# A change to a kernel

A Trainium2 kernel in raw Bass. Each change is traced through the code before it is run; then its result is given, and at the end why.

## The inputs

From the reference program:

~~~python
D_MODEL = 1024
BATCH = 1
SEQ = 512
DEPTH = 1
HEAD_DIM = 64
N_HEADS_A = 4
N_HEADS_C = 4
N_HEADS_D = 4
CONV_CH = 4 * HEAD_DIM
CONV_K = 3
MIX_WIDTH = (N_HEADS_A + N_HEADS_C + N_HEADS_D) * HEAD_DIM + CONV_CH
N_GROUPS = MIX_WIDTH // HEAD_DIM
BLOCK = 128
CMP_LEN = 32
CMP_STRIDE = 16
CMP_HIDDEN = 256
SEL_BLOCK = 64
N_SELECT = 16
NSA_WINDOW = 512
N_NSA_BRANCH = 3
DILATED_CONFIGS = ((128, 1), (512, 4), (2048, 16))
D_FF = -(-(8 * D_MODEL) // (3 * 256)) * 256
A_COLS = N_HEADS_A * HEAD_DIM + 6 * HEAD_DIM + N_NSA_BRANCH * N_HEADS_A
IN_COLS = A_COLS + 3 * CONV_CH + 3 * N_HEADS_C * HEAD_DIM + 3 * N_HEADS_D * HEAD_DIM
NEG_INF = -1e30
FORCE_SCORE = 1e6
RMS_EPS = 1e-6
DEPTH_2 = 4
N_MIXERS = 4
N_A = (DEPTH_2 + 3) // 4
N_B = (DEPTH_2 + 2) // 4
N_C = (DEPTH_2 + 1) // 4
N_D = DEPTH_2 // 4
A_HEADS = 4
A_DV = D_MODEL // A_HEADS
A_DK = A_DV // 2
A_CHUNK = 64
A_IN = 2 * A_HEADS * A_DK + 2 * A_HEADS * A_DV + 2 * A_HEADS
B_HEAD_DIM = 64
B_WINDOW = 128
def setup_inputs(seed=0):
    out = dict(first_inputs(seed))
    for name, value in second_inputs(seed + 1).items():
        if name != "x":
            out[name + "_2"] = value
    return out
def setup_inputs(seed=0):
    import zlib
    import numpy as np
    out = dict(_drawn_inputs(seed))
    spreads = {}
    factors = {'g_q_nsa': 8.0,
     'g_k_cmp': 8.0,
     'g_k_slc': 8.0,
     'g_k_win': 8.0,
     'pe_k_cmp': 6.171,
     'g_q_dil': 8.0,
     'g_k_dil': 6.82,
     'g_out': 3.294,
     'g_ffn': 4.542,
     'ada_b_2': 5.364,
     'mlstm_norm_2': 64.0,
     'swa_sinks_2': 8.0,
     'hgrn_lower_bounds_2': 5.836,
     'hgrn_norm_2': 8.0,
     'diff_norm_2': 31.824}
    for name, (base, spread) in spreads.items():
        noise = np.random.default_rng([zlib.crc32(name.encode()), seed]).standard_normal(out[name].shape)
        drawn = base * np.exp(spread * noise) if base else spread * noise
        out[name] = jnp.asarray(drawn.astype(out[name].dtype))
    for name, factor in factors.items():
        out[name] = (out[name] * factor).astype(out[name].dtype)
    return out
~~~

## The kernel

This version passes the check below. Parts that the changes do not touch are left out, as marked.

~~~python
from collections import namedtuple
from contextlib import ExitStack, contextmanager
import numpy as np
import concourse.bass as bass
import concourse.mybir as mybir
F32 = mybir.dt.float32
F32R = mybir.dt.float32r
I32 = mybir.dt.int32
ACT = mybir.ActivationFunctionType
ALU = mybir.AluOpType
AX_X = mybir.AxisListType.X
P = 128
S = 512
D = 1024
DT = D // P
HD = 64
FF = 2816
FT = FF // P
TT = S // P
SLOT = 8 * P
RING = 4
# ... lines 22 to 24 left out
CMP_LEN, CMP_STRIDE = 32, 16
NCMP = (S - CMP_LEN) // CMP_STRIDE + 1
NSA_HEADS = 4
# ... lines 28 to 34 left out
SCALE = HD ** -0.5
# ... lines 36 to 53 left out
VALUES_AND_BLOCKS = "vbbvbbvbbvbb"
TILE_ORDER = {1: SWA_ORDER, 3: DIFF_ORDER}
ROPE_PARTNER = [*range(8, 16), *range(8), *range(16, 32)]
IN_PROJ = {"first": (FIRST_TILES, FIRST_VALUES), 0: (MLSTM_TILES, MLSTM_VALUES), 1: (SWA_TILES, SWA_VALUES),
# ... lines 58 to 65 left out
    for step in HG_STEPS:
        for hd, lv in step:
# ... lines 68 to 81 left out
    at = 0
    for name, width in [("g_mix", 8), ("g_ffn", 8), ("g_out", 8), ("g_q_nsa", 1), ("g_k_slc", 1), ("g_k_win", 1),
                        ("g_k_cmp", 1), ("g_q_dil", 1), ("g_k_dil", 1), ("conv_w", 6), ("pe", 32), ("gate_w", 96),
                        ("b_gate", 12), ("w2", 256), ("ada_b", 192), ("ln_g", 64), ("ln_b", 64),
                        ("mlstm_gw", 64), ("mlstm_b", 2), ("mlstm_norm", 8), ("sinks", 16), ("lower", 32),
                        ("hgrn_norm", 8), ("diff_norm", 1), ("diff_lambda", 256)]:
# ... lines 88 to 92 left out
LAYER_CONST = 1024
BIG_CONST = 3 * S
def constants():
    p, f = np.arange(P)[:, None], np.arange(P)[None, :]
    u = np.arange(S)[None, :]
    ident = (p == f).astype(np.float32)
# ... lines 99 to 102 left out
    mult = (dist <= 128).astype(int) + (dist % 4 == 0) + (dist % 16 == 0)
    logmult = np.where((dist >= 0) & (mult > 0), np.log(np.maximum(mult, 1)) / SCALE, NEG)
    big = np.concatenate([dist, causal, logmult], 1).astype(np.float32)
# ... lines 106 to 120 left out
    inv = np.zeros((P, 1), np.float32)
# ... lines 122 to 125 left out
    for at in (2, 4):
# ... lines 127 to 132 left out
    return kept, big, layer
PARTS_SPLIT = 3 * DT + FT
# ... lines 135 to 141 stand in the diff
    return sum(len(IN_PROJ[p][0]) + len(IN_PROJ[p][1]) + 2 * DT + 2 * FT for p in parts)
class Counts(dict):
    def __missing__(self, key):
        return 0
    def add(self, **more):
        for key, by in more.items():
            self[key] = self[key] + by
# ... lines 149 to 155 left out
def wait(eng, semaphore, value):
    if not isinstance(value, int) or value > 0:
        eng.wait_ge(semaphore, value)
def stream_length(parts):
    n = 0
    for part in parts:
        tiles, values = IN_PROJ[part]
        n += len(tiles) + len(values) + n_gates(part) + (8 if part == "first" else 0) + DT + 2 * FT + 3 * DT
    return n
def program(nc, xT, wstream, ada, cond, cols, kept, bigc, layerc, pos, yT, parts):
    slots_total = stream_length(parts)
    ctx = ExitStack()
    with ctx:
        base = 16512
        top = [0]
        def place(name, shape, dt, at=None):
            size = int(np.prod(shape[1:]))
            if at is None:
                at = top[0]
                top[0] += -(-size // 8) * 8
            return nc.alloc_sbuf_tensor_at(name, shape, dt, offset=base + 4 * at)
        x = place("x", [P, DT, S], F32)
        h_at = top[0]
        h_hi = place("h_hi", [P, DT, S], F32R)
        h_lo = place("h_lo", [P, DT, S], F32R)
        big = top[0]
# ... lines 182 to 191 left out
        lc = place("layer_const", [P, LAYER_CONST], F32)
        ada_part = place("ada_part", [P, 8], F32)
        mod = [place(f"mod{r}", [P, 48], F32) for r in range(2)]
        small = place("small", [P, 160], F32)
        ln_cols = place("ln_cols", [P, 4, 8], F32)
        ln_small = place("ln_small", [P, 6, TT], F32)
# ... lines 198 to 203 left out
        proj = place("proj", [P, 24, S], F32, big)
        first_v = place("first_v", [P, TT, S], F32, big + 19 * S)
        v_slc = place("v_slc", [P, TT, 2, HD], F32, big + 23 * S)
        v_win = place("v_win", [P, TT, 2, HD], F32, big + 8 * S)
        vcmp = place("vcmp", [32, 2, HD], F32, h_at + 4 * S)
# ... lines 209 to 219 stand in the diff
        blk_parts = place("blk_parts", [P, 2, 16, 2, 32], F32R, s1 + 1024)
# ... lines 221 to 230 left out
        ml_e = place("ml_e", [P, CWS], F32, big + 12288)
        ml_a = [place(f"ml_a{r}", [P, CWS], F32, big + 12288 + (1 + r) * CWS) for r in range(2)]
        ml_x = place("ml_x", [P, 4, S], F32, big + 12288 + 3 * CWS)
# ... lines 234 to 240 stand in the diff
        dil_keys = place("dil_keys", [P, 2, 2, S], F32, h_at + 12 * S)
# ... lines 242 to 257 left out
        bank = [ctx.enter_context(nc.psum_tensor(f"bank{b}", [P, S], F32)) for b in range(8)]
# ... lines 259 to 267 left out
        ident, ones, block64 = kept_at("ident"), kept_at("ones"), kept_at("block64")
# ... lines 269 to 272 left out
            return co[:, a + j:a + j + n]
# ... lines 274 to 282 stand in the diff
        df_sum = [small[:, 6 + 2 * r:8 + 2 * r] for r in range(3)]
        df_inv = [small[:, 12 + 2 * r:14 + 2 * r] for r in range(3)]
        inv_rms = small[:, 80:144]
        wide = rt
        ml_den = bank[NORM_SUMS[0]][:, 0:4 * TT]
        neg_sinks = small[:, 0:16]
# ... lines 289 to 296 left out
        names = ["const_loaded", "layer_const_loaded", "pos_loaded", "hi_done", "lo_done", "slot_used", "lin_free", "value_done",
                 "ada_used", "ada_mod", "cond_loaded", "cond_done", "sil_done", "part_hi", "part_lo", "n_sq", "n_sum",
# ... lines 299 to 305 stand in the diff
                 "rope_ang", "ml_gate", "ml_pre", "ml_log", "ml_rows", "ml_turn", "ml_w", "ml_ms", "ml_dd", "g_kept", "g_wide",
# ... lines 307 to 309 left out
        sm = namedtuple("Semaphores", names)(*[ctx.enter_context(nc.semaphore(name)) for name in names])
        raw_loaded = [ctx.enter_context(nc.semaphore(f"raw_loaded{r}")) for r in range(RING)]
# ... lines 312 to 359 stand in the diff
        def item(src, mat, scale, gain, out, mul=None):
            return dict(src=src, mat=mat, scale=scale, gain=gain, out=out, mul=mul)
# ... lines 362 to 403 left out
        def mod_col(layer, sub, kind, j, n=1):
# ... lines 405 to 408 left out
        H_SCALE, H_SHIFT, X_SCALE, X_SHIFT = range(4)
# ... lines 410 to 492 left out
        def _(pool):
# ... lines 494 to 533 left out
                def link(ins):
                    nonlocal steps
                    steps += 1
                    ins.then_inc(sm.conv_step, 1)
                    pool.wait_ge(sm.conv_step, steps)
# ... lines 539 to 556 left out
            for at, part in enumerate(parts):
                tiles, values = IN_PROJ[part]
                inputs = len(tiles) + len(values) + n_gates(part) + (8 if part == "first" else 0)
# ... lines 560 to 570 left out
                if part == 3:
                    for hd in range(8):
# ... lines 573 to 578 left out
                        nc.gpsimd.tensor_scalar(k, k, block64[:, 0:1], float(HD), ALU.mult,
                                                ALU.mult).then_inc(sm.df_keys, 1)
# ... lines 581 to 589 stand in the diff
                low_to(first_slot + inputs + LEAD)
# ... lines 591 to 597 left out
        def _(pe):
            n = Counts()
            mm, turn = nc.tensor.matmul, nc.tensor.transpose
# ... lines 601 to 709 left out
                def add(c, mt):
                    if c == 3:
                        n.add(ln=1)
                        pe.wait_ge(sm.ln_part, n["ln"])
                        mm(bank[5][:, :], ones, total[:, :], start=True, stop=True).then_inc(sm.ln_pivot, 1)
# ... lines 715 to 777 left out
            def out_spread(part, items, t):
                wait(pe, sm.g_out, n["gn"] + t - 1 if t >= 2 else 0)
                group_spread(part, items, t, bank[NORM_SPREAD[part][t % 2]])
            def normed_linear(part, items, summed):
                c, few = 0, len(items) == 4
                for t in range(len(items)):
# ... lines 784 to 793 left out
                    if few and t == 1:
# ... lines 795 to 834 stand in the diff
                    if step < len(DF_UNITS):
                        hd, i = DF_UNITS[step]
                        w = (i + 1) * P
                        for c in range(2):
                            wait(pe, sm.att_ready, a + 2 * step + c - 2 if 2 * step + c >= 3 else 0)
                            if i + c == 0:
                                pe.wait_ge(sm.df_keys, hd + 1)
                            mm(bank[1 + (2 * step + c) % 3][:, 0:w], proj[:, hd, i * P:(i + 1) * P],
# ... lines 843 to 849 stand in the diff
                        op.then_inc(sm.att_turned, 1)
                    if step >= 3:
                        u = step - 3
                        hd, i = DF_UNITS[u]
                        pe.wait_ge(sm.att_copied, a + u + 1)
                        wait(pe, sm.att_out, g + u - 1 if u >= 2 else 0)
# ... lines 856 to 867 left out
            def first_values():
# ... lines 869 to 921 left out
# ... lines 922 to 940 stand in the diff
                    e, q, k = hd % 2, half(4 + hd // 2, hd), half(15 + hd // 2, hd)
                    wait(pe, sm.st_arg, hd - 1)
# ... lines 943 to 954 left out
                def values(hd):
# ... lines 956 to 1094 left out
                residual_tiles(0, hid_hi, hid_lo, [8, 8, 6], sums, parts_from=n["part"])
                n.add(part=FT)
            pe.wait_ge(sm.const_loaded, 48)
            for at, part in enumerate(parts):
# ... lines 1099 to 1117 left out
                pe.wait_ge(sm.layer_const_loaded, 16 * n["lc"])
                pe.wait_ge(sm.lin_free, n["mt"])
                if part == "first":
                    first_mixer()
                elif part == 0:
# ... lines 1123 to 1129 stand in the diff
                    pe.wait_ge(sm.mix_ready, n["mix"] + 1)
# ... lines 1131 to 1136 left out
                residual_tiles(EARLY, h_hi, h_lo, [8], sum_squares if part == "first" else pivot(sums_out[0]))
# ... lines 1138 to 1143 left out
        def _(act):
            n = Counts()
            fn = nc.scalar.activation
            def link(ins):
                n.add(act_chain=1)
                ins.then_inc(sm.act_chain, 1)
                act.wait_ge(sm.act_chain, n["act_chain"])
# ... lines 1151 to 1253 left out
            def group_norms(part, items, late, last_out):
                c = 0
                for t in range(len(items)):
# ... lines 1257 to 1260 left out
                    if t == 0:
                        last_out()
                        group_squares(part, items, late)
# ... lines 1264 to 1287 stand in the diff
                    if step >= 2:
                        u = step - 2
                        w = (DF_UNITS[u][1] + 1) * P
                        act.wait_ge(sm.att_turned, a + u + 1)
                        wait(act, sm.att_pv, a + u - 1 if u >= 2 else 0)
                        fn(df_pt[u % 2][:, 0:w], bank[4 + u % 2][:, 0:w], ACT.Copy).then_inc(sm.att_copied, 1)
                    if step < len(DF_UNITS):
                        w, r = (DF_UNITS[step][1] + 1) * P, step % 3
                        for c in range(2):
                            act.wait_ge(sm.att_ready, a + 2 * step + c + 1)
                            p = df_p[r][:, c, 0:w]
                            fn(p, p, ACT.Exp, bias=df_min[r][:, c:c + 1], scale=-1.0,
                               accum_out=df_sum[r][:, c:c + 1]).then_inc(sm.att_exp, 1)
# ... lines 1301 to 1305 left out
            def first_projections():
# ... lines 1307 to 1326 left out
                fn(hid_pre[0:HD, 0, :], bank[4][0:HD, 0:32], ACT.Square).then_inc(sm.cmp_sq, 1)
# ... lines 1328 to 1335 stand in the diff
                    wait(act, sm.st_attn, hd - 1)
# ... lines 1337 to 1341 left out
                def logs(hd):
                    fn(st_e[hd % 2][:, :], st_e[hd % 2][:, :], ACT.Ln, bias=1.0).then_inc(sm.st_log, 1)
# ... lines 1344 to 1357 left out
                def between(step):
                    if step <= 10 and step % 2 == 0:
# ... lines 1360 to 1371 stand in the diff
                    act.wait_ge(sm.rope_ang, 2 * n["rt"] - 1 + f)
# ... lines 1373 to 1472 left out
            for at, part in enumerate(parts):
# ... lines 1474 to 1497 left out
                act.wait_ge(sm.lin_free, n["mt"])
                act.wait_ge(sm.layer_const_loaded, 16 * n["lc"])
                if part == "first":
                    first_mixer()
                    n.add(mix=1)
# ... lines 1503 to 1509 stand in the diff
                    diff_attention()
# ... lines 1511 to 1522 left out
                if part == "first":
                    k, mt = n["slot"], n["mt"]
                    def whole(c):
# ... lines 1526 to 1543 left out
        def _(dve):
            n = Counts()
            v = nc.vector
            def link(ins):
                n.add(dve_chain=1)
                ins.then_inc(sm.dve_chain, 1)
                dve.wait_ge(sm.dve_chain, n["dve_chain"])
# ... lines 1551 to 1609 left out
            def tile_done(slots):
                n.add(slot=slots)
                dve.wait_ge(sm.slot_used, n["slot"])
                n.add(mt=1)
                return bank[(n["mt"] - 1) % 4]
# ... lines 1615 to 1620 left out
            def keep(tiles, values, between=lambda t: None, order=None):
                for t in range(tiles):
                    if order:
                        rope(order[t], tile_done(1))
                    else:
# ... lines 1626 to 1635 stand in the diff
                        between(tiles + t)
                dve.wait_ge(sm.lin_free, n["mt"])
            def add_residual(slots):
                for m in range(DT):
                    b = tile_done(slots)
                    v.tensor_tensor(x[:, m, :], b[:, :], x[:, m, :], ALU.add).then_inc(sm.lin_free, 1)
                dve.wait_ge(sm.lin_free, n["mt"])
# ... lines 1643 to 1724 left out
            def group_norms(part, items, before=lambda t: None):
                few = len(items) == 4
                for t in range(1, len(items)):
                    before(t)
                    if t == (3 if few else 4):
                        group_inverse(part, items, 1)
# ... lines 1731 to 1771 stand in the diff
                    if step < len(DF_UNITS):
                        w, r = (DF_UNITS[step][1] + 1) * P, step % 3
                        for c in range(2):
                            dve.wait_ge(sm.att_scores, a + 2 * step + c + 1)
                            wait(dve, sm.att_turned, a + step - 2 if step >= 3 else 0)
# ... lines 1777 to 1779 left out
                    if 1 <= step <= len(DF_UNITS):
                        u = step - 1
                        w, r = (DF_UNITS[u][1] + 1) * P, u % 3
                        p0, p1, inv = df_p[r][:, 0, 0:w], df_p[r][:, 1, 0:w], df_inv[r]
# ... lines 1784 to 1797 left out
            def first_between(t):
# ... lines 1799 to 1817 left out
                elif t == 17:
                    for kv in range(2):
                        dve.wait_ge(sm.blk_hi_done, kv + 1)
                        v.tensor_tensor(blk_lo[:, kv, :, :], blk[:, kv, :, :], blk_hi[:, kv, :, :].bitcast(F32),
                                        ALU.subtract).then_inc(sm.blk_lo_done, 1)
# ... lines 1823 to 1832 stand in the diff
# ... lines 1833 to 1836 left out
                last = VALUES_AND_BLOCKS.rindex("v") + 1
                for t in range(TT):
                    v.tensor_copy(first_v[:, t, :], value_tile(t, last)[:, :]).then_inc(sm.lin_free, 1)
# ... lines 1840 to 1843 left out
                for t in range(4, len(items)):
                    group_widen("in", items, t + 1)
# ... lines 1846 to 1875 stand in the diff
                    for b, at, w in ST_PIECES:
                        op = v.tensor_scalar(st_z[hd % 2][:, at:at + w], bank[3 * (hd % 2) + b][:, 0:w], SCALE, None,
# ... lines 1878 to 2165 left out
            for at, part in enumerate(parts):
# ... lines 2167 to 2186 left out
                dve.wait_ge(sm.layer_const_loaded, 16 * n["lc"])
                if part == "first":
                    first_mixer()
                elif part == 0:
                    mlstm()
# ... lines 2192 to 2198 stand in the diff
                    dve.wait_ge(sm.rope_out, n["rope"])
# ... lines 2200 to 2203 left out
                elif part == 1:
                    dve.wait_ge(sm.att_out, n["att_g"])
# ... lines 2206 to 2220 left out
    rows = w.shape[0] // P
# ... lines 2222 to 2232 left out
    for part in parts:
# ... lines 2234 to 2240 left out
        tiles, values = IN_PROJ[part]
# ... lines 2242 to 2294 left out
    kept, big, layer = constants()
# ... lines 2296 to 2310 left out
~~~

## The check

Each version is built for the chip and then run in the instruction-level simulator with its race detector on. The run must end, and the outputs must be finite and agree with the reference within bounds. A version can fail by a data race, a semaphore race, a deadlock, NaN or inf, wrong values, a read of memory that it has not written, or a refusal by the build. The simulator fills memory that was never written with NaN and refuses most reads of bytes that still belong to an earlier tile.

## Change 1, to the kernel above

~~~diff
--- before.py
+++ after.py
@@ -135,7 +135,7 @@
 def mix_steps(part):
     return {"first": 1, 1: 1, 3: 1}.get(part, 0)
 def n_groups(part):
-    return {"first": 8 * TT, 1: 8 * TT, 3: 8 * TT}.get(part, 0)
+    return {"first": 4 * TT, 1: 8 * TT, 3: 8 * TT}.get(part, 0)
 def n_gates(part):
     return len(GATE_TILES.get(part, []))
 def lin_total(parts):
@@ -209,11 +209,14 @@
         tables = place("tables", [P, 3, S], F32, big + 12288)
         s1 = big + 12288 + 3 * S
         AT = {}
-        for name, at in (("first", s1), ("late", big + 13312)):
+        for name, at, more in (("first", s1, h_at + 5 * S), ("late", big + 13312, big + 13312 + 3104)):
+            whole = place(f"att_p_{name}", [P, 4, 520], F32, at)
+            p0 = 0 if name == "first" else 260
             AT[name] = dict(
-                s=[place(f"att_s_{name}{r}", [P, 520], F32, at + r * 520) for r in range(2)],
-                p=[place(f"att_p_{name}{r}", [P, 520], F32, at + 1040 + r * 520) for r in range(2)],
-                pt=[place(f"att_pt_{name}{r}", [P, S], F32, at + 2080 + r * S) for r in range(2)])
+                s=[whole[:, r, 0:520 - p0] for r in range(4)], p=[whole[:, r, p0:520] for r in range(4)],
+                sink=[whole[:, e:4:2, 2 * P:2 * P + 1] for e in range(2)],
+                pt=[place(f"att_pt_{name}{r}", [P, S], F32, (at + 2080, at + 2592, more)[r]) for r in range(3)],
+                tok=[place(f"att_tok_{name}{r}", [P, P], F32, more + S + r * P) for r in range(2)])
         bias = place("bias", [P, 4, S], F32, s1 + 3104)
         cmp_bias = place("cmp_bias", [P, 4, TT * NCMP], F32, s1 + 5152)
         blk = place("blk", [P, 2, 16, 32], F32, s1)
@@ -234,7 +237,7 @@
         ml_r = place("ml_rows", [8, 8, S], F32, big + 36 * S)
         ml_d = place("ml_d", [P, S], F32, ada_at)
         ml_t = place("ml_t", [P, S], F32, ada_at + S)
-        swa_v = place("swa_v", [P, 2, 2, TT, P], F32, big + 14 * S)
+        swa_v = place("swa_v", [P, TT, 2, HD], F32, big + 14 * S)
         swa_k = place("swa_k", [P, 2, 2, S], F32, big + 10 * S)
         key_rows = place("key_rows", [P, 2, 2, S], F32, h_at)
         dil_bias = place("dil_bias", [P, 4, S], F32, h_at + 8 * S)
@@ -274,9 +277,8 @@
         dist, causal, logmult = tables[:, 0, :], tables[:, 1, :], tables[:, 2, :]
         gates = small[:, 0:48]
         kcmp = small[:, 48:80]
-        att_min = [small[:, 144 + r:145 + r] for r in range(2)]
-        att_sum = [small[:, 146 + r:147 + r] for r in range(2)]
-        att_inv = [small[:, 148 + r:149 + r] for r in range(2)]
+        att_min = [ln_small[:, 0, r:r + 1] for r in range(4)]
+        att_sum = ln_small[:, 1:4, :].rearrange("p a t -> p (a t)")
         lam = small[:, 150:151]
         lam_w = small[:, 151:157]
         df_min = [small[:, 2 * r:2 * r + 2] for r in range(3)]
@@ -299,7 +301,7 @@
                  "n_root", "n_inv", "n_spread", "h_ready", "ln_part", "ln_pivot", "ln_centred", "ln_squared", "ln_added", "ln_residual", "ln_sum", "ln_moment",
                  "ln_var_done", "ln_root", "ln_inv", "ln_spread", "ln_times", "ln_y", "ln_x",
                  "x_scaled", "g_sq", "g_sum", "g_root", "g_inv", "g_spread", "g_out", "att_scores", "att_ready",
-                 "att_exp", "att_normed", "att_turned", "att_copied", "att_pv", "att_out", "gate_in", "gate_pre",
+                 "att_exp", "att_normed", "att_turned", "att_copied", "att_pv", "att_token", "att_side", "att_out", "gate_in", "gate_pre",
                  "gate_out", "blk_ready", "blk_hi_done", "blk_lo_done", "cmp_hidden", "cmp_act", "cmp_mm", "cmp_sq",
                  "cmp_root", "v_turned", "v_out", "conv_step", "dil_ready", "mix_ready", "st_scores", "st_abs", "st_log", "st_keep",
                  "st_suffix", "st_arg", "st_attn", "st_pv", "st_out", "rope_ready", "rope_turned", "rope_out",
@@ -312,48 +314,48 @@
         ada_loaded = [ctx.enter_context(nc.semaphore(f"ada_loaded{r}")) for r in range(ADA_RING)]
         def half(tile_index, head):
             return proj[HD * (head % 2):HD * (head % 2) + HD, tile_index, :]
-        def job(q, k, width, bias_ap, values, **more):
-            return dict(q=q, k=k, w=width, bias=bias_ap, v=values, sink=None, vis=None, gate=None, first=True,
-                        last=True, row=0, size=HD, dest=None, off=0, new_sink=False, keys=0) | more
-        def head_pairs(heads):
-            return [(hd, i) for pair in range(0, heads, 2) for i in range(TT) for hd in (pair, pair + 1)]
-        def nsa_jobs():
-            jobs = []
-            for hd, i in head_pairs(NSA_HEADS):
-                b, e = HD * (hd % 2), hd % 2
-                q = half(hd // 2, hd)[:, i * P:(i + 1) * P]
-                both = proj[:, hd // 2, i * P:(i + 1) * P]
-                w = (i + 1) * P
-                common = dict(row=b, dest=q)
-                tok = dict(bias_ap=bias[:, hd, S - w:S])
-                gate = [gates[:, i * 12 + hd * 3 + br:i * 12 + hd * 3 + br + 1] for br in range(3)]
-                jobs.append(job(q, kcmp[b:b + HD, 0:NCMP], NCMP, cmp_bias[:, hd, i * NCMP:(i + 1) * NCMP],
-                                [(vcmp[0:NCMP, :, :], NCMP)], vis=lc[:, 124 + i * NCMP:124 + (i + 1) * NCMP],
-                                gate=gate[0], last=False, **common))
-                jobs.append(job(both, key_rows[:, e, 0, 0:w], w, values=[(v_slc[:, j, :, :], P) for j in range(i + 1)],
-                                gate=gate[1], first=False, last=False, **tok, **common))
-                jobs.append(job(both, key_rows[:, e, 1, 0:w], w, values=[(v_win[:, j, :, :], P) for j in range(i + 1)],
-                                gate=gate[2], first=False, **tok, **common))
-            return jobs
-        def dil_jobs():
-            jobs = []
-            for hd, i in head_pairs(4):
-                q, w = half(6 + hd // 2, hd)[:, i * P:(i + 1) * P], (i + 1) * P
-                jobs.append(job(proj[:, 6 + hd // 2, i * P:(i + 1) * P], dil_keys[:, hd % 2, hd // 2, 0:w], w,
-                                dil_bias[:, hd, S - w:S],
-                                [(first_v[:, j, 256 + hd // 2 * P:256 + (hd // 2 + 1) * P], P) for j in range(i + 1)],
-                                row=HD * (hd % 2), dest=q))
-            return jobs
-        def swa_jobs():
-            jobs = []
-            for hd, i in head_pairs(16):
-                kv, lo = hd // 8, max(0, i - 1)
-                q, w = proj[:, hd // 2, i * P:(i + 1) * P], (i + 1 - lo) * P
-                jobs.append(job(q, swa_k[:, hd % 2, kv, lo * P:(i + 1) * P], w, lc[:, 512 - w:512],
-                                [(swa_v[:, kv, hd % 2, j, :], P) for j in range(lo, i + 1)],
-                                sink=neg_sinks[:, hd:hd + 1], new_sink=i == 0, off=2 * P - w, size=P, dest=q,
-                                first=hd % 2 == 0, last=hd % 2 == 1))
-            return jobs
+        def job(q, k, width, bias_ap, values, sink=None, off=0, new_sink=False):
+            return dict(q=q, k=k, w=width, bias=bias_ap, v=values, sink=sink, off=off, new_sink=new_sink)
+        def unit(jobs, dest, gate=None, half=None):
+            return dict(jobs=jobs, dest=dest, gate=gate, half=half, last=half != 0)
+        def pair_tiles(heads):
+            return [(pair, i) for pair in range(heads // 2) for i in range(TT)]
+        def nsa_units():
+            units = []
+            for pair, i in pair_tiles(NSA_HEADS):
+                both, w = proj[:, pair, i * P:(i + 1) * P], (i + 1) * P
+                for e in range(2):
+                    hd, b = 2 * pair + e, HD * e
+                    tok = bias[:, hd, S - w:S]
+                    jobs = [job(both[b:b + HD, :], kcmp[b:b + HD, 0:NCMP], NCMP,
+                                cmp_bias[:, hd, i * NCMP:(i + 1) * NCMP], [(vcmp[0:NCMP, 0, :], NCMP)])]
+                    for kind, v in ((0, v_slc), (1, v_win)):
+                        jobs.append(job(both, key_rows[:, e, kind, 0:w], w, tok,
+                                        [(v[:, j, 0, :], P) for j in range(i + 1)]))
+                    units.append(unit(jobs, both, gates[:, i * 12 + hd * 3:i * 12 + hd * 3 + 3], e))
+            return units
+        def dil_units():
+            units = []
+            for pair, i in pair_tiles(4):
+                both, w = proj[:, 6 + pair, i * P:(i + 1) * P], (i + 1) * P
+                units.append(unit([job(both, dil_keys[:, e, pair, 0:w], w, dil_bias[:, 2 * pair + e, S - w:S],
+                                       [(first_v[:, j, 256 + (2 * pair + e) * HD:256 + (2 * pair + e + 1) * HD], P)
+                                        for j in range(i + 1)]) for e in range(2)], both))
+            return units
+        def swa_units():
+            units = []
+            for pair, i in pair_tiles(16):
+                kv, lo = pair // 4, max(0, i - 1)
+                both, w = proj[:, pair, i * P:(i + 1) * P], (i + 1 - lo) * P
+                units.append(unit([job(both, swa_k[:, e, kv, lo * P:(i + 1) * P], w, lc[:, 512 - w:512],
+                                       [(swa_v[:, j, kv, :], P) for j in range(lo, i + 1)],
+                                       sink=neg_sinks[:, 2 * pair + e:2 * pair + e + 1], new_sink=i == 0, off=2 * P - w)
+                                   for e in range(2)], both))
+            return units
+        def steps_of(units):
+            return [(u, c) for u in range(len(units)) for c in range(len(units[u]["jobs"]))]
+        def ends_unit(units, steps, j):
+            return 0 <= j < len(steps) and steps[j][1] == len(units[steps[j][0]]["jobs"]) - 1
         DF_UNITS = [(hd, i) for hd in range(8) for i in range(TT)]
         def df_keys_of(hd, c):
             return df_k[:, hd, :] if c else proj[:, 8 + hd, :]
@@ -581,9 +583,7 @@
                 if part == 1:
                     low_to(first_slot + LEAD + 2)
                     pool.wait_ge(sm.lin_free, lin_total(parts[:at]))
-                    nc.gpsimd.memset(swa_k[:, :, :, :], 0.0)
-                    op = nc.gpsimd.memset(swa_v[:, :, :, :, :], 0.0)
-                    op.then_inc(sm.swa_zero, 1)
+                    nc.gpsimd.memset(swa_k[:, :, :, :], 0.0).then_inc(sm.swa_zero, 1)
                 if part == 2:
                     low_to(first_slot + len(tiles) + len(values) + LEAD)
                     hgrn()
@@ -795,40 +795,47 @@
                         out_spread(part, items, t + 2)
                 n.add(gn=len(items), gq=2)
                 early_done()
-            def attention(jobs, bufs, tail=False, between=lambda step: None, outs=4):
-                a, g = n["att"], n["att_g"]
-                for step in range(len(jobs) + 3):
-                    if step < len(jobs):
-                        j, it = step, jobs[step]
-                        wait(pe, sm.att_ready, a + j - 1)
-                        wait(pe, sm.df_keys, it["keys"])
-                        mm(bank[j % 2][:, 0:it["w"]], it["q"], it["k"], start=True,
+            def attention(units, bufs, side=(6, 7), tail=False, between=lambda step: None):
+                a, g, u0, steps = n["att"], n["att_g"], n["unit"], steps_of(units)
+                for step in range(len(steps) + 7):
+                    if step < len(steps):
+                        u, c = steps[step]
+                        it = units[u]["jobs"][c]
+                        wait(pe, sm.att_ready, a + step - 1)
+                        mm(bank[step % 2][:, 0:it["w"]], it["q"], it["k"], start=True,
                            stop=True).then_inc(sm.att_scores, 1)
-                    if 2 <= step <= len(jobs) + 1:
-                        j, it = step - 2, jobs[step - 2]
-                        pe.wait_ge(sm.att_normed, a + j + 1)
+                    if 2 <= step <= len(steps) + 1:
+                        j = step - 2
+                        u, c = steps[j]
+                        it = units[u]["jobs"][c]
+                        pe.wait_ge(sm.att_exp, a + j + 1)
                         wait(pe, sm.att_copied, a + j - 1)
                         at = it["off"]
                         for t, (_, keys) in enumerate(it["v"]):
-                            op = turn(bank[2 + j % 2][0:keys, t * P:(t + 1) * P], bufs["p"][j % 2][:, at:at + keys],
+                            op = turn(bank[2 + j % 2][0:keys, t * P:(t + 1) * P], bufs["p"][j % 4][:, at:at + keys],
                                       ident)
                             at += keys
                         op.then_inc(sm.att_turned, 1)
-                    if step >= 3:
-                        j, it = step - 3, jobs[step - 3]
+                    if 4 <= step <= len(steps) + 3:
+                        j = step - 4
+                        u, c = steps[j]
+                        it = units[u]["jobs"][c]
                         pe.wait_ge(sm.att_copied, a + j + 1)
-                        if it["first"]:
-                            g += 1
-                            wait(pe, sm.att_out, g - outs)
-                        out = bank[4 + g % outs][:, 0:P]
+                        if c == 0:
+                            wait(pe, sm.att_token, u0 + u - 1)
                         for t, (v, keys) in enumerate(it["v"]):
-                            op = mm(out, v, bufs["pt"][j % 2][0:keys, t * P:(t + 1) * P],
-                                    start=it["first"] and t == 0, stop=it["last"] and t == len(it["v"]) - 1)
+                            op = mm(bank[4 + u % 2][:, c * HD:(c + 1) * HD], bufs["pt"][j % 3][0:keys, t * P:(t + 1) * P],
+                                    v, start=t == 0, stop=t == len(it["v"]) - 1)
                         op.then_inc(sm.att_pv, 1)
+                    if ends_unit(units, steps, step - 6) and units[steps[step - 6][0]]["last"]:
+                        pe.wait_ge(sm.att_token, u0 + steps[step - 6][0] + 1)
+                        wait(pe, sm.att_out, g - len(side) + 1)
+                        turn(bank[side[g % len(side)]][:, 0:P], bufs["tok"][g % 2][:, :], ident).then_inc(sm.att_side, 1)
+                        g += 1
                     between(step)
-                    if tail and step > len(jobs):
+                    if tail and step > len(steps):
                         idle_products(0, 1)
-                n.add(att=len(jobs), att_g=sum(it["last"] for it in jobs))
+                n.add(att=len(steps), unit=len(units), att_g=sum(it["last"] for it in units))
             def diff_attention():
                 a, g, items = n["att"], n["att_g"], out_norms(3)
                 for step in range(len(DF_UNITS) + 3):
@@ -843,7 +850,7 @@
                                df_keys_of(hd, c)[:, 0:w], start=True, stop=True).then_inc(sm.att_scores, 1)
                     if 2 <= step <= len(DF_UNITS) + 1:
                         u = step - 2
-                        pe.wait_ge(sm.att_normed, a + u + 1)
+                        pe.wait_ge(sm.att_normed, u + 1)
                         wait(pe, sm.att_copied, a + u - 1 if u >= 2 else 0)
                         for t in range(DF_UNITS[u][1] + 1):
                             op = turn(bank[4 + u % 2][:, t * P:(t + 1) * P], df_p[u % 3][:, 0, t * P:(t + 1) * P], ident)
@@ -922,19 +929,21 @@
                 idle_products(7, 4)
             def first_mixer():
                 pe.wait_ge(sm.mix_ready, 1)
-                attention(nsa_jobs(), AT["first"], tail=True)
+                attention(nsa_units(), AT["first"], tail=True)
                 stick_breaking()
                 pe.wait_ge(sm.dil_ready, 1)
                 items = out_norms("first")
                 def between(step):
                     if 3 <= step <= 13 and step % 2 == 1:
                         group_sum("first", items, (step - 3) // 2)
-                    elif step == 14:
+                    elif step == 16:
                         group_sum("first", items, 6)
-                    elif step >= 17:
-                        pe.wait_ge(sm.att_out, n["att_g"] + step - 4)
-                        out_spread("first", items, step - 17)
-                attention(dil_jobs(), AT["first"], between=between, outs=3)
+                    elif step == 19:
+                        out_spread("first", items, 0)
+                    elif step == 20:
+                        pe.wait_ge(sm.att_token, n["unit"] + 7)
+                        out_spread("first", items, 1)
+                attention(dil_units(), AT["first"], side=(6,), between=between)
             def stick_breaking():
                 suffix, shut = lc[:, 384:512], lc[:, 640:768]
                 def scores(hd):
@@ -1123,7 +1132,7 @@
                     mlstm()
                 elif part == 1:
                     pe.wait_ge(sm.mix_ready, n["mix"] + 1)
-                    attention(swa_jobs(), AT["late"])
+                    attention(swa_units(), AT["late"])
                 elif part == 2:
                     hgrn()
                 else:
@@ -1264,24 +1273,27 @@
                     if t == (1 if part == 0 else 2):
                         group_root(part, items, 1)
                 n.add(gn=len(items), part=c)
-            def attention(jobs, bufs, between=lambda step: None):
-                a = n["att"]
-                for step in range(len(jobs) + 1):
-                    if step < len(jobs):
-                        j, it = step, jobs[step]
+            def attention(units, bufs, between=lambda step: None):
+                a, steps = n["att"], steps_of(units)
+                for step in range(len(steps) + 2):
+                    if step < len(steps):
+                        u, c = steps[step]
+                        it = units[u]["jobs"][c]
                         span = slice(it["off"], it["off"] + it["w"] + (it["sink"] is not None))
-                        act.wait_ge(sm.att_ready, a + j + 1)
-                        wait(act, sm.att_turned, a + j - 1)
-                        fn(bufs["p"][j % 2][:, span], bufs["s"][j % 2][:, span], ACT.Exp, bias=att_min[j % 2],
-                           scale=-1.0, accum_out=att_sum[j % 2]).then_inc(sm.att_exp, 1)
-                    if step >= 1:
-                        j, it = step - 1, jobs[step - 1]
+                        at = 3 * (u % 4) + c
+                        act.wait_ge(sm.att_ready, a + step + 1)
+                        wait(act, sm.att_turned, a + step - 3)
+                        fn(bufs["p"][step % 4][:, span], bufs["s"][step % 4][:, span], ACT.Exp, bias=att_min[step % 4],
+                           scale=-1.0, accum_out=att_sum[:, at:at + 1]).then_inc(sm.att_exp, 1)
+                    if step >= 2:
+                        j = step - 2
+                        it = units[steps[j][0]]["jobs"][steps[j][1]]
                         act.wait_ge(sm.att_turned, a + j + 1)
-                        wait(act, sm.att_pv, a + j - 1)
+                        wait(act, sm.att_pv, a + j - 2)
                         r, w = it["v"][0][1], len(it["v"]) * P
-                        fn(bufs["pt"][j % 2][0:r, 0:w], bank[2 + j % 2][0:r, 0:w], ACT.Copy).then_inc(sm.att_copied, 1)
+                        fn(bufs["pt"][j % 3][0:r, 0:w], bank[2 + j % 2][0:r, 0:w], ACT.Copy).then_inc(sm.att_copied, 1)
                     between(step)
-                n.add(att=len(jobs))
+                n.add(att=len(steps))
             def diff_attention():
                 a, items = n["att"], out_norms(3)
                 for step in range(len(DF_UNITS) + 2):
@@ -1328,8 +1340,8 @@
                 act.wait_ge(sm.cmp_mm, 2)
                 fn(hid_pre[0:HD, 1, :], bank[4][0:HD, 64:96], ACT.Sqrt, bias=eps6[0:HD, :]).then_inc(sm.cmp_root, 1)
             def first_mixer():
-                attention(nsa_jobs(), AT["first"])
-                act.wait_ge(sm.att_out, TT * NSA_HEADS)
+                attention(nsa_units(), AT["first"])
+                act.wait_ge(sm.att_out, 2 * TT)
                 act.wait_ge(sm.conv_step, 14)
                 def sizes(hd):
                     act.wait_ge(sm.st_scores, hd + 1)
@@ -1360,12 +1372,12 @@
                         if step == 0:
                             act.wait_ge(sm.st_out, 4)
                         group_squares("first", items, step // 2)
-                    elif step == 12:
-                        act.wait_ge(sm.att_out, TT * NSA_HEADS + 8)
+                    elif step == 14:
+                        act.wait_ge(sm.att_out, 3 * TT)
                         group_squares("first", items, 6)
-                    elif step == 15:
+                    elif step == 17:
                         group_root("first", items, 0)
-                attention(dil_jobs(), AT["first"], between)
+                attention(dil_units(), AT["first"], between)
             def rope_tables():
                 n.add(rt=1)
                 for f in range(2):
@@ -1503,7 +1515,7 @@
                 elif part == 0:
                     mlstm()
                 elif part == 1:
-                    attention(swa_jobs(), AT["late"])
+                    attention(swa_units(), AT["late"])
                 elif part == 2:
                     hgrn()
                 else:
@@ -1626,10 +1638,7 @@
                         v.tensor_copy(proj[:, t, :], tile_done(1)[:, :]).then_inc(sm.lin_free, 1)
                     between(t)
                 if len(values) == 1:
-                    turned = tile_done(1)[:, :].rearrange("p (t g d) -> p g t d", t=TT, g=2)
-                    for e in range(2):
-                        op = v.tensor_copy(swa_v[:, :, e, :, HD * e:HD * e + HD], turned)
-                    op.then_inc(sm.lin_free, 1)
+                    v.tensor_copy(swa_v.rearrange("p t g d -> p (t g d)"), tile_done(1)[:, :]).then_inc(sm.lin_free, 1)
                 else:
                     for t, out in enumerate(values):
                         v.tensor_copy(out, value_tile(t, TT)[:, :]).then_inc(sm.lin_free, 1)
@@ -1731,41 +1740,53 @@
                     group_widen(part, items, t + 1)
                     group_norm(items, t, NORM_SPREAD[part])
                 n.add(gn=len(items), part=DT, gsum=DT)
-            def attention(jobs, bufs, between=lambda step: None, outs=4):
-                a, g = n["att"], n["att_g"]
-                for step in range(len(jobs) + 4):
-                    if step < len(jobs):
-                        j, it = step, jobs[step]
-                        s, w, sink = bufs["s"][j % 2], it["w"], it["sink"]
+            def attention(units, bufs, side=(6, 7), between=lambda step: None):
+                a, g, moved, steps = n["att"], n["att_g"], n["att_g"], steps_of(units)
+                for step in range(len(steps) + 8):
+                    if step < len(steps):
+                        u, c = steps[step]
+                        it = units[u]["jobs"][c]
+                        s, w, sink = bufs["s"][step % 4], it["w"], it["sink"]
                         span = slice(it["off"], it["off"] + w)
-                        dve.wait_ge(sm.att_scores, a + j + 1)
-                        wait(dve, sm.att_exp, a + j - 1)
+                        dve.wait_ge(sm.att_scores, a + step + 1)
+                        wait(dve, sm.att_turned, a + step - 3)
                         if it["new_sink"]:
-                            v.tensor_copy(s[:, 2 * P:2 * P + 1], sink)
-                        v.tensor_tensor_reduce(s[:, span], bank[j % 2][:, 0:w], it["bias"], -SCALE,
+                            wait(dve, sm.att_exp, a + step - 1)
+                            v.tensor_copy(bufs["sink"][step % 2], sink.unsqueeze(2).to_broadcast([P, 2, 1]))
+                        v.tensor_tensor_reduce(s[:, span], bank[step % 2][:, 0:w], it["bias"], -SCALE,
                                                BIG if sink is None else sink, ALU.add, ALU.min,
-                                               att_min[j % 2]).then_inc(sm.att_ready, 1)
-                    if 1 <= step <= len(jobs):
-                        j, it = step - 1, jobs[step - 1]
-                        p, inv = bufs["p"][j % 2][:, it["off"]:it["off"] + it["w"]], att_inv[j % 2]
-                        dve.wait_ge(sm.att_exp, a + j + 1)
-                        link(v.reciprocal(inv, att_sum[j % 2]))
-                        if it["vis"] is not None:
-                            link(v.tensor_tensor(inv, inv, it["gate"], ALU.mult))
-                            op = v.scalar_tensor_tensor(p, p, inv, it["vis"], ALU.mult, ALU.mult)
-                        elif it["gate"] is not None:
-                            op = v.tensor_scalar(p, p, inv, it["gate"], ALU.mult, ALU.mult)
+                                               att_min[step % 4]).then_inc(sm.att_ready, 1)
+                    if ends_unit(units, steps, step - 2):
+                        u, c = steps[step - 2]
+                        inv = att_sum[:, 3 * (u % 4):3 * (u % 4) + c + 1]
+                        dve.wait_ge(sm.att_exp, a + step - 1)
+                        link(v.reciprocal(inv, inv))
+                        if units[u]["gate"] is not None:
+                            link(v.tensor_tensor(inv, inv, units[u]["gate"], ALU.mult))
+                    if ends_unit(units, steps, step - 5):
+                        u, c = steps[step - 5]
+                        inv, out = att_sum[:, 3 * (u % 4):3 * (u % 4) + c + 1], bank[4 + u % 2]
+                        tok, half_at = bufs["tok"][g % 2], units[u]["half"]
+                        dve.wait_ge(sm.att_pv, a + step - 4)
+                        wait(dve, sm.att_side, g - 1)
+                        if half_at is None:
+                            for e in range(2):
+                                op = v.tensor_scalar(tok[:, e * HD:(e + 1) * HD], out[:, e * HD:(e + 1) * HD],
+                                                     inv[:, e:e + 1], None, ALU.mult)
                         else:
-                            op = v.tensor_scalar(p, p, inv, None, ALU.mult)
-                        op.then_inc(sm.att_normed, 1)
-                    if step >= 4 and jobs[step - 4]["last"]:
-                        j, it = step - 4, jobs[step - 4]
-                        g += 1
-                        dve.wait_ge(sm.att_pv, a + j + 1)
-                        rows = slice(it["row"], it["row"] + it["size"])
-                        v.tensor_copy(it["dest"], bank[4 + g % outs][rows, 0:P]).then_inc(sm.att_out, 1)
+                            tok = tok[:, half_at * HD:(half_at + 1) * HD]
+                            link(v.tensor_scalar(tok, out[:, 0:HD], inv[:, 0:1], None, ALU.mult))
+                            link(v.scalar_tensor_tensor(tok, out[:, HD:2 * HD], inv[:, 1:2], tok, ALU.mult, ALU.add))
+                            op = v.scalar_tensor_tensor(tok, out[:, 2 * HD:3 * HD], inv[:, 2:3], tok, ALU.mult, ALU.add)
+                        op.then_inc(sm.att_token, 1)
+                        g += units[u]["last"]
+                    if ends_unit(units, steps, step - 7) and units[steps[step - 7][0]]["last"]:
+                        dve.wait_ge(sm.att_side, moved + 1)
+                        v.tensor_copy(units[steps[step - 7][0]]["dest"],
+                                      bank[side[moved % len(side)]][:, 0:P]).then_inc(sm.att_out, 1)
+                        moved += 1
                     between(step)
-                n.add(att=len(jobs), att_g=sum(it["last"] for it in jobs))
+                n.add(att=len(steps), att_g=moved - n["att_g"])
             def diff_attention():
                 a, g, items = n["att"], n["att_g"], out_norms(3)
                 for step in range(len(DF_UNITS) + 4):
@@ -1823,10 +1844,8 @@
             def first_values():
                 items = first_norms()
                 dve.wait_ge(sm.v_turned, 1)
-                for e in range(2):
-                    v.tensor_copy(v_slc[:, :, e, :], bank[7][:, 0:256].rearrange("p (t d) -> p t d", t=TT))
-                    op = v.tensor_copy(v_win[:, :, e, :], bank[7][:, 256:512].rearrange("p (t d) -> p t d", t=TT))
-                op.then_inc(sm.v_out, 1)
+                v.tensor_copy(v_slc[:, :, 0, :], bank[7][:, 0:256].rearrange("p (t d) -> p t d", t=TT))
+                v.tensor_copy(v_win[:, :, 0, :], bank[7][:, 256:512].rearrange("p (t d) -> p t d", t=TT)).then_inc(sm.v_out, 1)
                 group_inverse("in", items, 0)
                 group_widen("in", items, 0)
                 for t in range(4):
@@ -1846,30 +1865,32 @@
                     group_norm(items, t, [(n["mt"] + q) % 4 for q in range(4)])
                 n.add(gn=len(items), gsum=len(items))
                 dve.wait_ge(sm.cmp_mm, 2)
-                for e in range(2):
-                    v.tensor_copy(vcmp[0:NCMP, e, :], bank[5][0:NCMP, 256:256 + HD])
+                v.tensor_copy(vcmp[0:NCMP, 0, :], bank[5][0:NCMP, 256:256 + HD])
+                dve.wait_ge(sm.gate_out, 1)
+                seen = gates.rearrange("p (t h b) -> p t h b", t=TT, b=3)[:, :, :, 0]
+                v.tensor_tensor(seen, seen, lc[:, 124:248].rearrange("p (t n) -> p t n", t=TT)[:, :, 0:1].to_broadcast(
+                    [P, TT, NSA_HEADS]), ALU.mult)
                 dve.wait_ge(sm.cmp_root, 1)
                 link(v.reciprocal(hid_pre[0:HD, 1, :], hid_pre[0:HD, 1, :]))
                 for b in (HD, 0):
                     op = v.scalar_tensor_tensor(kcmp[b:b + HD, :], bank[4][0:HD, 0:32], col("g_k_cmp")[0:HD, :],
                                                 hid_pre[0:HD, 1, :], ALU.mult, ALU.mult)
-                dve.wait_ge(sm.gate_out, 1)
                 op.then_inc(sm.mix_ready, 1)
                 dve.wait_ge(sm.lin_free, n["mt"])
                 dve.wait_ge(sm.mix_ready, 1)
             def first_mixer():
-                attention(nsa_jobs(), AT["first"])
+                attention(nsa_units(), AT["first"])
                 stick_breaking()
                 dve.wait_ge(sm.dil_ready, 1)
                 items = out_norms("first")
                 def between(step):
-                    if step == 16:
+                    if step == 18:
                         group_inverse("first", items, 0)
                         group_widen("first", items, 0)
                         group_widen("first", items, 1)
-                    elif step == 18:
+                    elif step == 21:
                         group_norm(items, 0, NORM_SPREAD["first"])
-                attention(dil_jobs(), AT["first"], between, 3)
+                attention(dil_units(), AT["first"], (6,), between)
             def stick_breaking():
                 def scaled(hd):
                     dve.wait_ge(sm.st_abs, hd + 1)
@@ -2192,7 +2213,7 @@
                 elif part == 1:
                     dve.wait_ge(sm.rope_out, n["rope"])
                     v.tensor_copy(lam_w[:, 4:5], eps6).then_inc(sm.mix_ready, 1)
-                    attention(swa_jobs(), AT["late"])
+                    attention(swa_units(), AT["late"])
                 elif part == 2:
                     hgrn()
                 else:
~~~

### Trace

1. Diff walk.
- `n_groups("first")`: 32 to 16.
- AT: one `whole` of 4x520 floats, three `pt`, two `tok`. "first" puts the extra buffers at h_at+5S, "late" at big+16416.
- `swa_v` shrinks to [P,TT,2,HD].
- `att_min` and `att_sum` move to `ln_small`. New semaphores are `att_token` and `att_side`.
- Jobs become units of 2 or 3 jobs. The pool memset of `swa_v` goes.
- PE, ACT and DVE `attention` are rewritten: scores in banks 0-1, transposes in 2-3, products in 4-5, return transposes in 6-7.
- The diff attention waits `att_normed` from `u + 1`. The `between` steps shift.
- `v_slc`, `v_win` and `vcmp` are written once. Gates are masked once, and the `gate_out` wait moves up.

2. Counts. NSA has 2 pairs x 4 tiles x 2 halves = 16 units, 48 steps, 8 groups with `last`. Dilated has 8 units, 16 steps, 8 groups. Their `att_out` total is 16 = 4*TT. SWA has 8 pairs x 4 = 32 units, 64 steps and 32 groups = 8*TT. `act.wait_ge(sm.att_out, 2 * TT)` is 8, the NSA total, and `3 * TT` is 12, after dilated pair 0. All agree.

3. Spaces. "first": `whole` is s1..s1+2080, `pt` fills to s1+3104, where `bias` begins. `pt[2]` is h_at+5S..6S and `tok` is 6S..6S+256. `key_rows` ends at 4S, `vcmp` at 4S+128, `dil_bias` starts at 8S and `dil_keys` at 12S. No overlap among these. "late" runs big+13312..17184; `swa_k` and `swa_v` end by big+15S. Hidden placements, the scratch of `group_squares` among them, cannot be checked.

4. Does in-place exponentiation lose scores? In "first", `s` and `p` are the same 520 columns. DVE writes slot step%4 after `wait(dve, sm.att_turned, a + step - 3)`, so job step-4 is already transposed. At step 4 that is a+1, job 0. ACT repeats the wait. `att_min[step % 4]` is covered too, since turned implies exponentiated.

5. "late" slots: s is columns 0:260, p is 260:520. SWA tile 0 has w=128, off=128, span 128:257; later tiles use 0:257. The sink column 256 lies inside `s`. `sink[e]` covers slots e and e+2, and SWA step parity is e, so both slots used by a head get its value. The other slot was last read by exp of step-2; `wait(dve, sm.att_exp, a + step - 1)` covers jobs through step-2. The broadcast is [P,1,1] to [P,2,1], legal in shape.

6. Sums. `at = 3 * (u % 4) + c` reaches 11, within 12 columns. Does exp of unit u overwrite an `inv` still needed? In SWA, unit u-4 ends at step 2u-7 and is consumed at DVE iteration 2u-2. The first exp of u waits `att_ready` from DVE iteration 2u, later on the strict FIFO that the Trainium skill's PSUM page states for VectorE. In NSA, consumption at 3u-5 precedes 3u. Closed. The reciprocal waits `a + step - 1`, exp of job step-2, and is linked before the gate product, also linked.

7. PSUM products. `mm(bank[4+u%2][:, c*HD:...], pt, v)` gives [128 tokens, 64], with 31 or 128 keys on both operands. Does `start=True` for c=1 spoil c=0? The Trainium skill's PSUM page says it clears bits, not data, and group c=0 is already finished. Reuse: at c==0 `wait(pe, sm.att_token, u0 + u - 1)` covers units through u-2, the bank's previous owner. DVE reads after `att_pv` for the last job, so no bank is shared during a read.

8. Other rings. `pt[j % 3]`: ACT waits `att_pv` a+j-2, job j-3. Bank 2+j%2: PE waits `att_copied` a+j-1, job j-2. `tok[g % 2]`: DVE waits `att_side` g-1, group g-2 turned. Side bank: PE waits `att_out` g-len+1, group g-len moved. Part 3 never increments `att_side`; it comes after first and 1 if parts are in numeric order, so g still matches.

9. Deadlock, middle step s. PE s: scores(s) needs ready(s-2); transpose(s-2) needs exp(s-2); product(s-4) needs copy(s-4), ACT iteration s-2; side(s-6) needs the token of DVE iteration s-1. DVE s needs scores(s), product(s-5) from PE s-1, side(s-7) from PE s-1. ACT s needs ready(s) and turned(s-2). Every need points backward or to an earlier line of iteration s. Ends: NSA PE runs to 54, covering 47+6=53; DVE runs to 55, covering 47+7=54.

10. Dilated `between`. Pair 0 ends at step 7, and `att_out` 12 comes at DVE 14. ACT 14 waits for it after exp(14) and copy(12). DVE 14 needs scores(14) and PE 13, which needs exp(11). No cycle. PE 16 sums item 6; ACT 17 roots; DVE 18 inverts; PE 19 spreads item 0; DVE 21 norms it. ACT 17 first needs turned(15), PE 17, which needs exp(15) and the token from DVE 16. PE 16 precedes it. Closed.

11. Banks of those norms. `NORM_SPREAD` is left out. At PE 19, product(15) has waited for copy 15, so banks 0-3 are free. At step 20 `att_token` +7 means unit 6 is read, leaving bank 4 free. Bank 5 still carries unit 7. The former job order was writing 4, 5 and 6 at its spread steps: step 17 put job 14 (g=31) into bank 5 and step 18 job 15 (g=32) into bank 6, so a first spread there would have clashed already. `side=(6,)` leaves bank 7 out of use, as `outs=3` did.

12. NSA tail. `idle_products(0, 1)` starts at step 49; bank 0 last held job 46, exponentiated before transpose(46) at step 48. Stick-breaking banks 3-5: copies and tokens have been awaited by PE. ACT waits `att_out` 8 before the stick chain.

13. Mask. Was `vis` per key? It multiplied every probability; now only key 0's column multiplies gate branch 0. Key 0 is the earliest block, so it is visible whenever any is, and `cmp_bias` already removes later ones. 4x31 columns give [P,4,1] broadcast to [P,4,4]. Index i*12+hd*3 matches (t h b). The `mix_ready` increment now follows the `gate_out` wait, but ACT raises `gate_out` long before it and without it, so the earlier wait adds no cycle. The later self-wait on `mix_ready` orders the gates.

14. Writers of the smaller buffers. `v_slc[:, :, 0, :]`, `v_win` and `vcmp[.., 0, :]` are written and only index 0 is read. `swa_v` gets all 512 columns in (t g d) order, read as [:, j, pair//4, :]. `swa_zero` still rises once. The key memset stays.

15. Output. `tok` holds tokens x (e d); its transpose is (e d) x tokens, the layout of `both`. NSA writes both halves before `g += units[u]["last"]`. Destination is written after both halves' scores. Chained `scalar_tensor_tensor` has one PSUM tensor and is linked. Diff attention's `u + 1` matches, as attention no longer increments `att_normed`.

16. Weighing: no printed line yields a race, cycle or wrong value. The riskiest access is the in-place exp slot reused by DVE, closed by `wait(dve, sm.att_turned, a + step - 3)`. Remaining doubt is hidden placements near h_at+5S and big+17184. The forecast is a pass.

Verdict before the run: it passes the check (chance of passing: 77 in 100).

### Result

The version passed the check. It also gave the right result on a Trainium2 chip.

## Why change 1 passed

A near version failed with a data race:

~~~text
RaceCondition: Single-core race (core 0)
WRITE(att_p_late_101) without proper synchronization with prior op READ(att_p_late_101) which is Activation instruction #688, but this WRITE is only synchronized with Activation instructions through #687.
Prior Instruction I-15241 : ACT Activation wait:S[att_turned]>=67 out=[dt.float32@att_p_late_101_set+1300:[[2080, 128], [1, 257]], dt.float32@ln_small_77_set+13:[[24, 128], [1, 1]]] in=[dt.float32@att_p_late_101_set+1040:[[2080, 128], [1, 257]], dt.float32@ln_small_77_set+2:[[24, 128], [1, 1]], -1, 0] func=ActivationFunctionType.Exp  update:S[att_exp]++1
[cut]
~~~

From that version to this one:

~~~diff
--- before.py
+++ after.py
@@ -1752,4 +1752,5 @@
                         wait(dve, sm.att_turned, a + step - 3)
                         if it["new_sink"]:
+                            wait(dve, sm.att_exp, a + step - 1)
                             v.tensor_copy(bufs["sink"][step % 2], sink.unsqueeze(2).to_broadcast([P, 2, 1]))
                         v.tensor_tensor_reduce(s[:, span], bank[step % 2][:, 0:w], it["bias"], -SCALE,
~~~

It holds because the sink copy waits for the exponential that still reads the other slot. `sink=[whole[:, e:4:2, 2 * P:2 * P + 1] for e in range(2)]` makes one DVE copy write column 256 of slots e and e+2. `wait(dve, sm.att_turned, a + step - 3)` frees only slot step%4. The other slot was last read by the exponential of step-2, and `wait(dve, sm.att_exp, a + step - 1)` covers it.

The near version lacks exactly that line. Its message names the ACT read: `wait:S[att_turned]>=67` is a + step - 3 with a = 48 + 16 = 64, so step 6. The input at +1040 is slot 2 (2 x 520), 257 columns wide, so it includes column 256. The sum column 13 - 4 = 9 is unit 3, c = 0.

The writer is cut off. It is likely the sink copy at step 8 (pair 1, tile 0), which writes slots 0 and 2. Before it, DVE had waited only for exponentials through step 5, in iteration 7's reciprocal, which fits "only synchronized … through #687". The added wait asks for 64 + 7 = 71, so jobs 0 to 6. The rule comes from the code's slot layout and the message.

The trace in hindsight. Step 5 decided it: it saw that a sink write covers slots e and e+2 and closed the other slot with the `att_exp` wait. Step 16 names another wait as the key one; that wait does not protect slot step-2.

Step 11 is false where it says the former order "was writing 4, 5 and 6 at its spread steps": steps 17 and 18 wrote banks 5 and 6, while job 13 (g=30) wrote bank 4 at step 16. That step also rested on the unprinted `NORM_SPREAD`, step 3 on unprinted placements, step 8 on the order of parts and step 13 on the unprinted `cmp_bias`. The pass settles these for the checked run, and the chip also gave the right result.

To carry over. When buffers become slots of one tensor and a strided write touches several slots at once, check the last reader of every slot written, not only of the slot that the current step uses.
